# A change to a kernel

A Trainium2 kernel in raw Bass. Each change is traced through the code before it is run; then its result is given, and at the end why.

## The inputs

From the reference program:

~~~python
D_MODEL = 1024
BATCH = 1
SEQ = 256
DEPTH = 2
D_MIX = D_MODEL
SSM_WIDTH = D_MIX // 2
SSM_CH = 16
SSM_GROUPS = SSM_WIDTH // SSM_CH
SSM_STATE = 64
GM_WIDTH = D_MIX - SSM_WIDTH
GM_HEADS = 4
GM_HEAD_DIM = GM_WIDTH // GM_HEADS
GM_CHUNK = 128
D_FF = ((8 * D_MODEL // 3 + 127) // 128) * 128
IN_COLS = SSM_WIDTH + 2 * GM_WIDTH
EPS = 1e-6
DT_MIN = 1e-3
DT_MAX = 1e-1
kernel_name = "hybrid_s5_gmlp_macaron"
_drawn_inputs = setup_inputs
def setup_inputs(seed: int = 0) -> dict:
    key = jax.random.key(seed)
    ks = jax.random.split(key, 26)
    f32 = jnp.float32
    nrm = lambda k, shape, scale: scale * jax.random.normal(k, shape, f32)
    gain = lambda k, shape: 1.0 + 0.05 * jax.random.normal(k, shape, f32)
    n_idx = jnp.arange(SSM_STATE, dtype=f32)
    return {
        "x": jax.random.normal(ks[0], (BATCH, SEQ, D_MODEL), f32),
        "norm_ffn1": gain(ks[1], (DEPTH, D_MODEL)),
        "ffn1_w_in": nrm(ks[2], (DEPTH, D_MODEL, 2 * D_FF), D_MODEL ** -0.5),
        "ffn1_w_out": nrm(ks[3], (DEPTH, D_FF, D_MODEL), D_FF ** -0.5),
        "norm_mix": gain(ks[4], (DEPTH, D_MODEL)),
        "mix_w_in": nrm(ks[5], (DEPTH, D_MODEL, IN_COLS), D_MODEL ** -0.5),
        "ssm_a_re": -0.5 + nrm(ks[6], (DEPTH, SSM_GROUPS, SSM_STATE), 0.01),
        "ssm_a_im": math.pi * n_idx + nrm(ks[7], (DEPTH, SSM_GROUPS, SSM_STATE), 0.01),
        "ssm_log_dt": jax.random.uniform(ks[8], (DEPTH, SSM_GROUPS), f32,
                                         math.log(DT_MIN), math.log(DT_MAX)),
        "ssm_b_re": nrm(ks[9], (DEPTH, SSM_GROUPS, SSM_STATE, SSM_CH), (2 * SSM_CH) ** -0.5),
        "ssm_b_im": nrm(ks[10], (DEPTH, SSM_GROUPS, SSM_STATE, SSM_CH), (2 * SSM_CH) ** -0.5),
        "ssm_c_re": nrm(ks[11], (DEPTH, SSM_GROUPS, SSM_CH, SSM_STATE), (2 * SSM_STATE) ** -0.5),
        "ssm_c_im": nrm(ks[12], (DEPTH, SSM_GROUPS, SSM_CH, SSM_STATE), (2 * SSM_STATE) ** -0.5),
        "ssm_d": nrm(ks[13], (DEPTH, SSM_GROUPS, SSM_CH), 1.0),
        "ssm_glu_w": nrm(ks[14], (DEPTH, SSM_GROUPS, SSM_CH, 2 * SSM_CH), SSM_CH ** -0.5),
        "ssm_glu_b": nrm(ks[15], (DEPTH, SSM_GROUPS, 2 * SSM_CH), 0.02),
        "gm_v_gain": gain(ks[16], (DEPTH, GM_WIDTH)),
        "gm_w_s": nrm(ks[17], (DEPTH, GM_HEADS, GM_CHUNK, GM_CHUNK), 0.5 * GM_CHUNK ** -0.5),
        "gm_b_s": 1.0 + nrm(ks[18], (DEPTH, GM_HEADS, GM_CHUNK), 0.1),
        "gain_ssm_out": gain(ks[19], (DEPTH, SSM_WIDTH)),
        "gain_gm_out": gain(ks[20], (DEPTH, GM_WIDTH)),
        "mix_w_out": nrm(ks[21], (DEPTH, D_MIX, D_MODEL), D_MIX ** -0.5),
        "norm_ffn2": gain(ks[22], (DEPTH, D_MODEL)),
        "ffn2_w_in": nrm(ks[23], (DEPTH, D_MODEL, 2 * D_FF), D_MODEL ** -0.5),
        "ffn2_w_out": nrm(ks[24], (DEPTH, D_FF, D_MODEL), D_FF ** -0.5),
        "norm_final": gain(ks[25], (D_MODEL,)),
    }
def setup_inputs(seed=0):
    import zlib
    import numpy as np
    out = dict(_drawn_inputs(seed))
    spreads = {}
    factors = {'ssm_a_re': 200.0,
     'ssm_glu_b': 2.83,
     'gm_v_gain': 5.142,
     'norm_ffn2': 2.919,
     'ssm_a_im': 26.688,
     'ssm_log_dt': 26.976,
     'ssm_b_re': 35.792,
     'ssm_b_im': 36.144,
     'ssm_c_re': 36.472,
     'ssm_c_im': 36.96}
    for name, (base, spread) in spreads.items():
        noise = np.random.default_rng([zlib.crc32(name.encode()), seed]).standard_normal(out[name].shape)
        drawn = base * np.exp(spread * noise) if base else spread * noise
        out[name] = __import__('jax').numpy.asarray(drawn.astype(out[name].dtype))
    for name, factor in factors.items():
        out[name] = (out[name] * factor).astype(out[name].dtype)
    return out
~~~

## The kernel

This version passes the check below. Parts that the changes do not touch are left out, as marked.

~~~python
import itertools
import math
from contextlib import ExitStack
import numpy as np
import concourse.bass as bass
from concourse import mybir
F32 = mybir.dt.float32
F32R = mybir.dt.float32r
I32 = mybir.dt.int32
ALU = mybir.AluOpType
ACT = mybir.ActivationFunctionType
AXX = mybir.AxisListType.X
DEPTH, L, D, P = 2, 256, 1024, 128
FF = 2816
KT = D // P
FT = FF // P
UB = FF // 256
G, CH, ST = 32, 16, 64
NQ = G // 2
T = 4
NC = L // T
HEADS = 4
EPS = 1e-6
RAW, RING = 3, 4
# ... lines 25 to 27 left out
DN2 = UP2 + 4 * UB
HALVES = DN2 + FT
UPS, DNS = (UP1, UP2), (DN1, DN2)
GAIN_OUT = 3 * KT * DEPTH
# ... lines 32 to 36 left out
HIDDEN_AT = (21, 22, 23, 24, 37, 38, 39, 40, 4 * UB + 5, 4 * UB + 6, 4 * UB + 7)
GROUPS_AT = (11, 16)
SLOT_GM, SLOT_SSM = (4, 5, 6, 7), (0, 1, 4, 5)
ACC_FFN1, ACC_GM, ACC_SSM, ACC_FFN2 = range(4)
END_ROWS = 3
# ... lines 42 to 51 stand in the diff
    return 3 * (4 * l + a)
def norm_no(l, i):
    return 3 * l + i
def banks_of_stages():
    roles, out = (0, 1, 2, 3), {}
    for l in range(DEPTH):
        for stage in ("ffn1", "mix", "ffn2"):
            out[l, stage] = roles
            c0, c1, t0, t1 = roles
            roles = (c1, c0, t0, t1) if stage == "mix" else (t1, c1, c0, t0)
    out[DEPTH, "end"] = roles
    return out
ROLES = banks_of_stages()
FIN = (512, 640)
END_BANK = 2 * ROLES[DEPTH - 1, "ffn2"][0]
def build(nc, a, out):
    stack = ExitStack()
    with stack:
        def sb(name, shape, dt=F32):
            return stack.enter_context(nc.sbuf_tensor(name, shape, dt))
        def sem(name):
            return stack.enter_context(nc.semaphore(name))
        with ExitStack() as first_use:
            h_hi = first_use.enter_context(nc.sbuf_tensor("h_hi", [P, FT, L], F32R))
            h_lo = first_use.enter_context(nc.sbuf_tensor("h_lo", [P, FT, L], F32R))
        u_blk = sb("u_blk", [P, NQ, 2, 32])
        t1 = sb("t1", [P, NQ, NC])
        t2 = sb("t2", [P, NQ, NC])
        t3 = sb("t3", [P, NQ, NC])
        ug = sb("ug", [P, 2, 512])
        vg = sb("vg", [P, 2, 512])
        vn = sb("vn", [P, 2, 512])
        rest = sb("rest", [P, 2 * FT * L - 7 * 1024])
# ... lines 85 to 93 stand in the diff
        x = sb("x", [P, 2, D])
        x_hi = sb("x_hi", [P, KT, L], F32R)
        x_lo = sb("x_lo", [P, KT, L], F32R)
# ... lines 97 to 131 stand in the diff
        gb_raw = sb("gb_raw", [2 * HEADS, P])
        bs_raw = sb("bs_raw", [HEADS, P])
# ... lines 134 to 139 stand in the diff
        vrs = sb("vrs", [P, 8])
        oss = sb("oss", [P, 2])
        oms = sb("oms", [P, 4])
        ors = sb("ors", [P, 4])
        bank = [stack.enter_context(nc.psum_tensor(f"bank{i}", [P, 512], F32)) for i in range(8)]
        raw_full = [sem(f"raw_full{i}") for i in range(RAW)]
        first_full = [sem("first_full0"), sem("first_full1"), sem("first_full2"), sem("first_full3")]
        hi_first, lo_first = sem("hi_first"), sem("lo_first")
        x_full = [sem("x_full0"), sem("x_full1")]
        gain_first = sem("gain_first")
        small_full, c_full, late_full = sem("small_full"), sem("c_full"), sem("late_full")
        gain_full, gfin_full, stored = sem("gain_full"), sem("gfin_full"), sem("stored")
        hi_done, lo_done, half_done = sem("hi_done"), sem("lo_done"), sem("half_done")
        acc_done, x_done = sem("acc_done"), sem("x_done")
        xT_done, xhi_done, xlo_done = sem("xT_done"), sem("xhi_done"), sem("xlo_done")
        sq_done, ms_done, rstd_done = sem("sq_done"), sem("ms_done"), sem("rstd_done")
        sil_done, hid_done, hT_done = sem("sil_done"), sem("hid_done"), sem("hT_done")
        hhi_done, hlo_done = sem("hhi_done"), sem("hlo_done")
        const_done, gain_t, gain_done = sem("const_done"), sem("gain_t"), sem("gain_done")
        pool_chain = sem("pool_chain")
        small_done, bp_done, prep_mm, prep_ev = sem("small_done"), sem("bp_done"), sem("prep_mm"), sem("prep_ev")
        pick_done = sem("pick_done")
        msb_done, ktw_done, tables_done, gw_full = sem("msb_done"), sem("ktw_done"), sem("tables_done"), sem("gw_full")
        ku_done = sem("ku_done")
        zs_done, u_done, e_done = sem("zs_done"), sem("u_done"), sem("e_done")
        rot_done, turn_done, scan_done, un_done = sem("rot_done"), sem("turn_done"), sem("scan_done"), sem("un_done")
        re_done, im_done = sem("re_done"), sem("im_done")
        v_done, vsq_done, vgm_done = sem("v_done"), sem("vsq_done"), sem("vgm_done")
        vss_done, vms_done, vrs_done, vn_done = sem("vss_done"), sem("vms_done"), sem("vrs_done"), sem("vn_done")
        ug_done, s_done, gm_done = sem("ug_done"), sem("s_done"), sem("gm_done")
        y_done, yg_done, yc_done, z_done, sig_done, o_done = (
            sem("y_done"), sem("yg_done"), sem("yc_done"), sem("z_done"), sem("sig_done"), sem("o_done"))
        osq_done, oadd_done, osum_done = sem("osq_done"), sem("oadd_done"), sem("osum_done")
        oss_done, oms_done, ors_done = sem("oss_done"), sem("oms_done"), sem("ors_done")
        yT_done, yhi_done, ylo_done = sem("yT_done"), sem("yhi_done"), sem("ylo_done")
# ... lines 175 to 180 stand in the diff
            return (t1, t2)[h][:].rearrange("p q n -> p (q n)")[:, 0:512]
        def spread(ap, n):
            return ap.unsqueeze(2).broadcast_to([ap.shape[0], ap.shape[1], n])
        def gain_of(l, i, k):
# ... lines 185 to 191 left out
        def hidden_bank(l, j, b):
            c0, _, t0, t1_ = ROLES[l, stage_of(2 * j)]
            if b == UB - 1:
                return bank[2 * c0]
            return bank[2 * (t1_ if b in (2, 3, 6, 7) else t0) + b % 2]
        def gate_bank(l, i, f):
            c0, c1, _, _ = ROLES[l, "mix"]
# ... lines 199 to 205 left out
        def _(sp):
            def room(l, c):
                n = l * HALVES // 2 + c
                if n >= RAW:
                    sp.wait_ge(lo_done, 2 * (n - RAW) + 2)
                return n % RAW
            def load_up(l, j, w_in, b, kk):
                s = room(l, UPS[j] // 2 + (2 * kk + b if l + j == 0 and b < 2 else 2 * b + kk))
                src = w_in[l].rearrange("(t p) m -> p t m", p=P)
                dst = raw[:, s, :].rearrange("p (t g m) -> p t g m", t=4, g=2)
                for g in range(2):
                    c = g * FF + b * 256
                    sp.dma_start(dst[:, :, g, :], src[:, 4 * kk:4 * kk + 4, c:c + 256]).then_inc(raw_full[s], 16)
            def load_first(w_in, b, tiles):
                src = w_in[0].rearrange("(t p) (g m) -> p t g m", p=P, g=2)
                dst = raw[:, b, :].rearrange("p (t g m) -> p t g m", t=4, g=2)
                full = ((first_full[0], first_full[1], first_full[3], raw_full[0]),
                        (first_full[2], first_full[2], raw_full[1], raw_full[1]))[b]
                for t in tiles:
                    sp.dma_start(dst[:, t], src[:, t, :, b * 256:b * 256 + 256]).then_inc(full[t], 32 if b == 0 and t == 3 else 16)
            def load_rows(l, c, w, k):
                s = room(l, c)
                src = w[l, k * P:(k + 2) * P, :].rearrange("(t p) m -> p t m", p=P)
                sp.dma_start(raw[:, s, :].rearrange("p (t m) -> p t m", t=2), src).then_inc(raw_full[s], 32)
            def load_in(l, j, kk):
                s = room(l, IN // 2 + 2 * j + kk)
# ... lines 232 to 237 stand in the diff
                if p == 0:
                    load_up(l, j, w_in, 0, 1)
                    load_up(l, j, w_in, 1, 1)
                for b in range(2 if p == 0 else 0, UB):
                    for kk in range(2):
                        load_up(l, j, w_in, b, kk)
                        if j == 0 and b == 2 and kk == 0:
                            if l == 0:
                                load_gains()
                            else:
                                sp.wait_ge(half_done, half(l, 0))
# ... lines 249 to 252 left out
                        load_late(l)
                    if j == 0 and 5 <= b < 9:
                        load_gate(l, b - 5)
                if p == 2 * DEPTH - 1:
# ... lines 257 to 263 stand in the diff
                for i, name in ((1, "norm_mix"), (2, "norm_ffn2")):
                    small(gain_rows[i * KT * DEPTH:(i + 1) * KT * DEPTH, :],
                          a[name].rearrange("l (t p) -> (l t) p", p=P), gain_full)
                for i, name in enumerate(("gain_ssm_out", "gain_gm_out")):
                    first = GAIN_OUT + i * 4 * DEPTH
                    small(gain_rows[first:first + 4 * DEPTH, :], a[name].rearrange("l (t p) -> (l t) p", p=P), gain_full)
# ... lines 270 to 322 left out
        def _(pe):
            mm = nc.tensor.matmul
            def three(o, hi_a, lo_a, hi_b, lo_b, first, last):
                mm(o, hi_a, hi_b, start=first, stop=False)
                mm(o, hi_a, lo_b, start=False, stop=False)
                return mm(o, lo_a, hi_b, start=False, stop=last)
# ... lines 329 to 336 left out
            def wide_half(l, i, h, hh, first_block, pair):
                s = half(l, h) % RING
                pe.wait_ge(lo_done, half(l, h) + 1)
                for k2 in range(2):
# ... lines 341 to 344 left out
                    for t in range(2):
                        tok = slice(t * P, t * P + P)
                        last = three(bank[2 * pair + t][:, :], x_hi[:, kt, tok], x_lo[:, kt, tok],
# ... lines 348 to 421 left out
            def rows_part(s, a_hi, a_lo, pairs, first, last, parts):
                for c, h in parts:
                    tok = slice(h * P, h * P + P)
# ... lines 425 to 430 left out
            def last_rows(l, h, a_of, pairs, c, t):
                tok, w = slice(t * P, t * P + P), slice(c * 512, c * 512 + 512)
                for q in range(2):
                    s = half(l, h + q) % RING
                    a_hi, a_lo = a_of(q)
                    ins = three(bank[2 * pairs[c] + t][:, :], a_hi[:, tok], a_lo[:, tok],
                                w_hi[:, s, w], w_lo[:, s, w], False, q == 1)
                    if c and t:
                        ins.then_inc(half_done, 1)
                    elif q:
                        ins.then_inc(acc_done, 1)
            def end_rows(l, h, pairs):
                for c, t, n in ((0, 0, 512), (1, 0, 512), (0, 1, 512), (1, 1, 256)):
                    tok, w = slice(t * P, t * P + P), slice(c * 512, c * 512 + n)
                    for q in range(END_ROWS):
                        if c == t == 0:
                            pe.wait_ge(lo_done, half(l, h + q) + 1)
                        s, k = half(l, h + q) % RING, FT - END_ROWS + q
# ... lines 449 to 454 stand in the diff
                          w_hi[:, s, 768:1024], w_lo[:, s, 768:1024], q == 0, q == END_ROWS - 1).then_inc(half_done, 1)
            def stage_end(l, h, a_of, pairs, nxt, prep=None):
                for q in range(2):
                    pe.wait_ge(lo_done, half(l, h + q) + 1)
                last_rows(l, h, a_of, pairs, 0, 0)
                last_rows(l, h, a_of, pairs, 0, 1)
                if prep is not None:
                    pe.wait_ge(prep_ev, prep * PREP + PREP - 1)
                last_rows(l, h, a_of, pairs, 1, 0)
                x_turn(*nxt, 0, 0)
                x_turn(*nxt, 0, 1)
                last_rows(l, h, a_of, pairs, 1, 1)
                if prep is not None:
                    pe.wait_ge(prep_ev, prep * PREP + PREP)
            def prep_turns(p, f, b, t):
# ... lines 470 to 475 left out
                if b == PREP_C:
                    pe.wait_ge(hlo_done, UB * f + 4)
# ... lines 478 to 501 left out
            def prep_groups(p, m, o_w, o_x, o_m):
# ... lines 503 to 513 left out
                for i in range(2):
                    for r in range(2):
                        for q in range(4):
                            n = 2 * m + i
                            ins = mm(o_x[32 * q:32 * q + 32, i * T * CH:(i + 1) * T * CH],
                                     cw[:, r, n * 4 + q, 0, :, :].rearrange("p g c -> p (g c)"),
# ... lines 520 to 525 stand in the diff
                if f == 0:
                    first_blocks()
                for b in range(0 if f else 2, UB):
                    up_block(l, j, b)
                pairs = (t1_, c1)
                if j == 0:
                    pe.wait_ge(prep_ev, l * PREP + 2)
                pe.wait_ge(hid_done, 2 * UB * f + 2 * (UB - 2) + 2)
# ... lines 534 to 539 stand in the diff
                    if k == 1:
                        for b in range(8, UB):
                            hidden_turn(l, j, b)
                        if j == 0:
                            prep_ws(l, bank[2 * c0 + 1])
                    if j == 0 and k in GROUPS_AT:
                        m = GROUPS_AT.index(k)
                        if m == 0:
                            pe.wait_ge(hlo_done, UB * f + UB)
                        prep_groups(l, m, (bank[2 * c0], bank[2 * c0 + 1]), bank[2 * t0 + 1], bank[2 * t0])
                    if j == 0 and k == FT - 3:
                        pe.wait_ge(prep_ev, l * PREP + PREP - 1)
                        m_turn(bank[2 * t0]).then_inc(prep_mm, 1)
                pe.wait_ge(hlo_done, UB * f + UB)
# ... lines 554 to 559 left out
            def in_block(l, b, part):
                c0, c1, t0, t1_ = ROLES[l, "mix"]
                for hh in part:
                    wide_half(l, 1, IN + 4 * b + hh, hh, b == 0, (c0, c1, c0)[b])
            def mix(l):
                c0, c1, t0, t1_ = ROLES[l, "mix"]
# ... lines 566 to 668 left out
                for c in range(2):
                    for t in range(2):
                        tok, w = slice(t * P, t * P + P), slice(c * 512, c * 512 + 512)
# ... lines 672 to 675 left out
                for k in range(2):
                    out_rows(4 + k, SLOT_SSM[k], 5 + k, (c1, c0), k == 0, False).then_inc(half_done, 1)
# ... lines 678 to 695 left out
            for l in range(DEPTH):
                ffn(l, 0)
                mix(l)
                ffn(l, 1)
# ... lines 700 to 705 stand in the diff
                if l == DEPTH:
# ... lines 707 to 712 stand in the diff
                    act.wait_ge(raw_full[s], (n // 2 // RAW + 1) * 32)
                if n >= RING:
                    act.wait_ge(half_done, n - RING + 1)
                A(w_hi[:, n % RING, :], raw[:, s, (n % 2) * 1024:(n % 2) * 1024 + 1024], ACT.Copy).then_inc(hi_done, 1)
            def x_split(l, i, c, tiles=range(4)):
                pair = ROLES[l, stage_of(i)][2 + c]
                for j in tiles:
                    k = 4 * c + j
                    act.wait_ge(xT_done, 4 * norm_no(l, i) + k // 2 + 1)
                    A(x_hi[:, k, :], turned(pair, j), ACT.Copy, scale=gain_of(l, i, k)).then_inc(xhi_done, 1)
            def squares(l, i, c, t):
                if l + i == 0:
                    act.wait_ge(x_full[c], 16 * T)
# ... lines 726 to 740 left out
            def first_in():
# ... lines 742 to 751 left out
                A(w_hi[:, 1, 0:512], raw[:, 0, 1024:1536], ACT.Copy).then_inc(hi_first, 1)
                act.wait_ge(raw_full[0], 32)
                A(w_hi[:, 1, 512:1024], raw[:, 0, 1536:2048], ACT.Copy).then_inc(hi_done, 1)
# ... lines 755 to 762 left out
            def gate(l, j, b):
                f = 2 * l + j
                pair = ROLES[l, stage_of(2 * j)][b % 2]
                act.wait_ge(half_done, half(l, UPS[j] + last_half(f, b)) + 1)
                if b == 0:
                    act.wait_ge(rstd_done, norm_no(l, 2 * j) + 1)
                if b > 1:
                    act.wait_ge(hid_done, 2 * UB * f + 2 * (b - 2) + 2)
                for t in range(2):
                    A(sil[:, b % 2, t, :], bank[2 * pair + t][:, 0:256], ACT.Silu,
# ... lines 773 to 780 stand in the diff
            def prep_c(p, o):
                act.wait_ge(prep_mm, p * PREP + 2)
                A(cd[:, 0, 0].rearrange("p q c -> p (q c)"), o[:, 0:256], ACT.Copy)
                A(cd[:, 0, 1].rearrange("p q c -> p (q c)"), o[:, 256:512], ACT.Copy, scale=-1.0).then_inc(prep_ev, 1)
            def prep_ws(p, o):
                act.wait_ge(prep_mm, p * PREP + 3)
                A(ws_t[:].rearrange("p i (j n) -> p i j n", j=T),
                  o.rearrange("p (i n j) -> p i j n", i=HEADS, j=T), ACT.Copy).then_inc(prep_ev, 1)
            def pick_rows():
                act.wait_ge(const_done, 1)
                for b in range(2):
                    A(eb[:, NQ - 1, b, 0:4 * CH].rearrange("p (a c) -> p a c", a=4),
                      ident[:].rearrange("p (a b c) -> p b a c", a=4, b=2)[:, b], ACT.Copy,
                      accum_out=pick[:, b:b + 1]).then_inc(pick_done, 1)
            def m_copy(m, o_m):
                for b in range(2):
                    ins = A(m_sb[:, m * 8:m * 8 + 8, CH * b:CH * b + CH].rearrange("p (a g) c -> p a g c", a=4),
                            o_m[:, 0:2 * P].rearrange("p (a b g c) -> p b a g c", a=4, b=2, g=2)[:, b], ACT.Copy,
                            scale=pick[:, b:b + 1])
                return ins
            def prep_groups(p, m, o_w, o_x, o_m):
                act.wait_ge(prep_mm, p * PREP + 4 + m)
                act.wait_ge(pick_done, 2)
                for i in range(2):
                    q = 8 * m + 4 * i
                    for b in range(2):
                        A(eb[:, q + b:q + 4:2], o_w[i].rearrange("p (k a m) -> p a k m", k=2, a=2), ACT.Copy,
                          scale=pick[:, b:b + 1])
                if m:
                    m_copy(m - 1, o_m)
                A(m_raw[:].rearrange("p i (s b c) -> p (i s) b c", s=T, b=2),
                  o_x[:, 0:2 * T * CH].rearrange("p (s c) -> p s c", s=2 * T).unsqueeze(2).broadcast_to([P, 2 * T, 2, CH]),
                  ACT.Copy).then_inc(prep_ev, 1)
            def ffn(l, j):
                f = 2 * l + j
                c0, c1, t0, t1_ = ROLES[l, stage_of(2 * j)]
                if f == 0:
                    first_in()
                else:
                    norm_in(l, 2 * j, UPS[j])
                for h in range(4 if f else 5, 4 * UB + FT + 2):
# ... lines 822 to 829 stand in the diff
                            A(gains[:, KT * DEPTH:GAINS], bank[2 * t1_ + 1][:, KT * DEPTH:GAINS],
                              ACT.Copy).then_inc(gain_done, 1)
                        if h == 4 * PREP_SMALL + 5:
                            prep_small(l, bank[2 * t1_])
                            if f == 0:
                                pick_rows()
                        if h == 4 * PREP_C + 7:
                            prep_c(l, bank[2 * t1_ + 1])
                        if h == 4 * UB + 8:
                            prep_ws(l, bank[2 * c0 + 1][:, :])
                        if h - 4 * UB - 3 in GROUPS_AT:
                            prep_groups(l, GROUPS_AT.index(h - 4 * UB - 3),
                                        (bank[2 * c0][:, :], bank[2 * c0 + 1][:, :]), bank[2 * t0 + 1], bank[2 * t0])
                        if h - 4 * UB - 3 == FT - 3:
                            act.wait_ge(prep_mm, l * PREP + PREP)
                            m_copy(1, bank[2 * t0]).then_inc(prep_ev, 1)
            def mix(l):
                c0, c1, t0, t1_ = ROLES[l, "mix"]
# ... lines 848 to 874 left out
                for t in range(2):
                    act.wait_ge(vrs_done, l * 2 + t + 1)
                    act.wait_ge(vgm_done, l * 2 + t + 1)
                    for i in range(HEADS):
                        w = slice(i * P, i * P + P)
                        A(vn[:, t, w], vg[:, t, w], ACT.Copy,
                          scale=vrs[:, t * HEADS + i:t * HEADS + i + 1]).then_inc(vn_done, 1)
# ... lines 882 to 911 left out
                for i in range(HEADS):
                    act.wait_ge(o_done, l * 4 + i + 1)
                    A(x_hi[:, SLOT_SSM[i], :], by_channel(t1, i), ACT.Copy,
                      scale=gain_out_of(l, 0, i)).then_inc(yhi_done, 1)
# ... lines 916 to 949 left out
            A(root[:, 1:2], ssq[:, 0:1], ACT.Sqrt, bias=ms_c[:, 1:2]).then_inc(root_done, 1)
            end_scale(1)
            ov = out[0].rearrange("(h n j) d -> h j n d", j=T, n=32)
            act.wait_ge(fin_done[1], 2)
            for j in range(2, T):
                act.dma_start(ov[1, j], x[32 * j:32 * j + 32, 1, :]).then_inc(stored, 16)
        @block.vector
        def _(dve):
            TT, TS, STT = nc.vector.tensor_tensor, nc.vector.tensor_scalar, nc.vector.scalar_tensor_tensor
            def split(l, h):
                if h >= HALVES:
                    l, h = l + 1, h - HALVES
                if l == DEPTH:
# ... lines 963 to 971 stand in the diff
                else:
                    dve.wait_ge(acc_done, sums(l, acc) + 2 * c + t + 1)
                xb = x[:, t, c * 512:c * 512 + 512]
                STT(xb, bank[2 * pair + t][:, :], scale, xb, ALU.mult, ALU.add).then_inc(x_done, 1)
            def x_rest(l, i, k):
                pair = ROLES[l, stage_of(i)][2 + k // 4]
                dve.wait_ge(xhi_done, 8 * norm_no(l, i) + k // 2 * 2 + 2)
                STT(x_lo[:, k, :], turned(pair, k % 4), gain_of(l, i, k), x_hi[:, k, :].bitcast(F32),
                    ALU.mult, ALU.subtract).then_inc(xlo_done, 1)
            def mean(n, t0=0, t1=2):
                STT(ms_c[:, t0:t1], ssq[:, t0:t1], EPS, ssq[:, 2 + t0:2 + t1], ALU.add, ALU.add).then_inc(ms_done, 1)
# ... lines 983 to 988 stand in the diff
                x_rest(l, i, 0)
                residual(before, acc, pairs[1], last_half, 1, 0, scales[0])
                residual(before, acc, pairs[1], last_half, 1, 1, scales[1])
                x_rest(l, i, 1)
# ... lines 993 to 1000 left out
            def first_tile(t, lo):
                c = t % 2 * 512
                TT(w_lo[:, t // 2, c:c + 512], raw[:, 0, t * 512:t * 512 + 512],
                   w_hi[:, t // 2, c:c + 512].bitcast(F32), ALU.subtract).then_inc(lo, 1)
            def first_in():
# ... lines 1006 to 1016 left out
                dve.wait_ge(hi_done, 2)
# ... lines 1018 to 1025 left out
            def hidden(l, j, b):
                f = 2 * l + j
                pair = ROLES[l, stage_of(2 * j)][b % 2]
                if b == 0:
                    dve.wait_ge(rstd_done, norm_no(l, 2 * j) + 1)
                if b > 3:
                    dve.wait_ge(hT_done, UB * f + b - 3)
                for t in range(2):
                    dve.wait_ge(sil_done, 2 * UB * f + 2 * b + t + 1)
# ... lines 1035 to 1044 stand in the diff
                    first_in()
                elif j == 0:
                    norm_in(l, 0, UPS[j], ACC_FFN2, (0.5, 0.5), DN2 + FT - 1)
                else:
                    norm_in(l, 2, UPS[j], ACC_SSM, (ors[:, 2:3], ors[:, 3:4]), OUT + KT - 1)
                for h in range(4 if f else 5, 4 * UB + FT + 1):
# ... lines 1051 to 1058 stand in the diff
                for h in range(4, 7):
                    split(l, IN + h)
                for h in range(2):
                    dve.wait_ge(zs_done, l * 4 + 2 * h + 2)
                    nc.vector.transpose(u_blk[:, :, h, :], zs(h).rearrange("p (q c) -> p q c", c=32)).then_inc(u_done, 1)
# ... lines 1064 to 1066 left out
                def turn_in(hf):
                    q = slice(8 * hf, 8 * hf + 8)
                    e_re, e_im = (bank[2 * t + hf][:, :].rearrange("p (q n) -> p q n", n=NC) for t in (t0, t1_))
                    dve.wait_ge(e_done, l * 2 + hf + 1)
                    TT(t1[:, q, :], e_re, cosn[:, q, :], ALU.mult).then_inc(rot_done, 1)
                    TT(t3[:, q, :], e_im, sinn[:, q, :], ALU.mult).then_inc(rot_done, 1)
                    TT(t2[:, q, :], e_im, cosn[:, q, :], ALU.mult).then_inc(rot_done, 1)
                    TT(h_re[:, q, 1:NC + 1], e_re, sinn[:, q, :], ALU.mult).then_inc(rot_done, 1)
# ... lines 1075 to 1130 left out
                for i in range(HEADS):
                    dve.wait_ge(yhi_done, l * 8 + 4 + i + 1)
                    dve.wait_ge(o_done, l * 4 + i + 1)
                    STT(x_lo[:, SLOT_SSM[i], :], by_channel(t1, i), gain_out_of(l, 0, i),
                        x_hi[:, SLOT_SSM[i], :].bitcast(F32), ALU.mult, ALU.subtract).then_inc(ylo_done, 1)
# ... lines 1136 to 1143 left out
                TS(oms[:, 2:4], bank[2 * t1_][:, 0:2], -1.0 / 512, EPS, ALU.mult, ALU.add).then_inc(oms_done, 1)
# ... lines 1145 to 1149 left out
            end = ROLES[DEPTH, "end"]
            def end_residual(c, t):
                w = slice(c * 512, c * 512 + 512)
                STT(x[:, t, w], bank[2 * end[c] + t][:, :], 0.5, x[:, t, w], ALU.mult, ALU.add).then_inc(x_done, 1)
            def end_gain(t, n, c0, c1):
                dve.wait_ge(x_done, residuals(DEPTH - 1, ACC_FFN2) + n)
# ... lines 1156 to 1161 stand in the diff
            end_residual(1, 0)
            end_gain(0, 2, 512, 1024)
            dve.wait_ge(sq_done, 12 * DEPTH + 2)
            mean(3 * DEPTH, 0, 1)
# ... lines 1166 to 1168 left out
            STT(x[:, 0, 0:512], x[:, 0, 0:512], rstd_c[:, 0:1], gfin[:, 0:512], ALU.mult, ALU.mult).then_inc(fin_done[0], 1)
            dve.wait_ge(acc_done, first_sum + 4)
            end_residual(1, 1)
            dve.wait_ge(half_done, half(DEPTH - 1, DN2 + FT - 1) + 1)
            dve.wait_ge(x_done, residuals(DEPTH - 1, ACC_FFN2) + 4)
            STT(x[:, 1, 768:1024], bank[END_BANK][:, 0:256], 0.5, x[:, 1, 768:1024], ALU.mult, ALU.add).then_inc(x_done, 1)
            end_gain(1, 4, 512, 768)
            dve.wait_ge(sq_done, 12 * DEPTH + 4)
            STT(ms_c[:, 1:2], ssq[:, 1:2], EPS, ssq[:, 3:4], ALU.add, ALU.add).then_inc(ms_part, 1)
# ... lines 1178 to 1185 left out
        def _(pool):
# ... lines 1187 to 1253 left out
            def prep_rest(p):
# ... lines 1255 to 1320 left out
                def pairs(ap):
# ... lines 1322 to 1430 left out
~~~

## The check

Each version is built for the chip and then run in the instruction-level simulator with its race detector on. The run must end, and the outputs must be finite and agree with the reference within bounds. A version can fail by a data race, a semaphore race, a deadlock, NaN or inf, wrong values, a read of memory that it has not written, or a refusal by the build. The simulator fills memory that was never written with NaN and refuses most reads of bytes that still belong to an earlier tile.

## Change 1, to the kernel above

~~~diff
--- before.py
+++ after.py
@@ -42,10 +42,19 @@
 FIRST = ((0, 0), (0, 1), (1, 0), (1, 1), (0, 2), (0, 3), (1, 2), (1, 3))
 def last_half(p, b):
     return 5 if p == b == 0 else 4 * b + 3
+SEVEN = (4, 5, 7, 8)
+N7 = len(SEVEN)
+FOLD_AT = 4 * UB + 2 * SEVEN[-1] + 5
+S3, S1, S2, S4 = range(4)
+T1, T3, T2, T4 = range(4)
+B11, B22, B21 = range(3)
 GATES_AT = [{last_half(p, b) + 4: b for b in range(UB)} for p in range(2 * DEPTH)]
 QUADRANT = (0, 2, 1, 3)
 def half(l, h):
     return l * HALVES + h
+def seven_of(h):
+    slot = (h - DN2) // 2
+    return SEVEN.index(slot) if h >= DN2 and slot in SEVEN else None
 def residuals(l, a):
     return 4 * (4 * l + a)
 def sums(l, a):
@@ -85,9 +94,31 @@
         with ExitStack() as first_use:
             bp = first_use.enter_context(nc.sbuf_tensor("bp", [P, 2, NQ // 2, T, 2, CH], F32))
             b_raw = first_use.enter_context(nc.sbuf_tensor("b_raw", [P, 2, NQ, CH], F32))
-        h_re = sb("h_re", [P, NQ, NC + 1])
-        h_im = sb("h_im", [P, NQ, NC + 1])
-        pad = sb("pad", [P, (10240 - 8 * NQ * (NC + 1)) // 4])
+        with ExitStack() as second_use:
+            h_re = second_use.enter_context(nc.sbuf_tensor("h_re", [P, NQ, NC + 1], F32))
+            h_im = second_use.enter_context(nc.sbuf_tensor("h_im", [P, NQ, NC + 1], F32))
+        hs_hi = sb("hs_hi", [P, 5, 512], F32R)
+        with ExitStack() as first_use:
+            cw = first_use.enter_context(nc.sbuf_tensor("cw", [P, 2, NQ, T + 1, 2, CH], F32))
+            eb = first_use.enter_context(nc.sbuf_tensor("eb", [P, NQ, 2, P], F32))
+            kt_w = first_use.enter_context(nc.sbuf_tensor("kt_w", [P, NQ, T, 32], F32))
+            cosn = first_use.enter_context(nc.sbuf_tensor("cosn", [P, NQ, NC], F32))
+            sinn = first_use.enter_context(nc.sbuf_tensor("sinn", [P, NQ, NC], F32))
+            decay = first_use.enter_context(nc.sbuf_tensor("decay", [P, NQ, NC], F32))
+            gw = first_use.enter_context(nc.sbuf_tensor("gw", [P, HEADS, 2, P], F32))
+            ws_raw = first_use.enter_context(nc.sbuf_tensor("ws_raw", [P, HEADS, P], F32))
+            vgain = first_use.enter_context(nc.sbuf_tensor("vgain", [P, 512], F32))
+            m_sb = first_use.enter_context(nc.sbuf_tensor("m_sb", [P, NQ, 32], F32))
+            m_raw = first_use.enter_context(nc.sbuf_tensor("m_raw", [P, 2, P], F32))
+            pt1 = first_use.enter_context(nc.sbuf_tensor("pt1", [P, NQ * 32], F32))
+            pt2 = first_use.enter_context(nc.sbuf_tensor("pt2", [P, NQ * 32], F32))
+        s_hi = sb("s_hi", [P, 2, 2048], F32R)
+        s_lo = sb("s_lo", [P, 2, 2048], F32R)
+        hs_lo = sb("hs_lo", [P, 5, 512], F32R)
+        sums_b = sb("sums_b", [P, 2, 2048])
+        gfin = sb("gfin", [P, D])[:, :]
+        xg = [sb("xg0", [P, D]), sb("xg1", [P, D])]
+        a21 = sb("a21", [P, 2, P])
         raw = sb("raw", [P, RAW, 2048])
         w_hi = sb("w_hi", [P, RING, 1024], F32R)
         w_lo = sb("w_lo", [P, RING, 1024], F32R)
@@ -97,35 +128,20 @@
         sil = sb("sil", [P, 2, 2, 256])
         hid = sb("hid", [P, 4, 2, 256])
         junk = [sil[:, t].rearrange("p h m -> p (h m)") for t in range(2)]
-        cw = sb("cw", [P, 2, NQ, T + 1, 2, CH])
-        eb = sb("eb", [P, NQ, 2, P])
-        gfin = eb[:, 0:4].rearrange("p q r m -> p (q r m)")
-        kt_w = sb("kt_w", [P, NQ, T, 32])
-        cosn = sb("cosn", [P, NQ, NC])
-        sinn = sb("sinn", [P, NQ, NC])
-        decay = sb("decay", [P, NQ, NC])
-        gw = sb("gw", [P, HEADS, 2, P])
-        ws_raw = sb("ws_raw", [P, HEADS, P])
         ws_p = cosn[:].rearrange("p q n -> p (q n)")[:, 0:HEADS * P].rearrange("p (i s) -> p i s", i=HEADS)
         ws_t = ws_raw
-        vgain = sb("vgain", [P, 512])
         ident = sb("ident", [P, P])
         neg_half = sb("neg_half", [P, 1])
         root = sb("root", [P, 2])
         neg_one = sb("neg_one", [P, 1])
         gain_rows = ws_p[0:GAINS, 0, :]
         gains = sb("gains", [P, GAINS])
-        xg = [eb[:, 4 + 4 * t:8 + 4 * t].rearrange("p q r m -> p (q r m)") for t in range(2)]
         ssq = sb("ssq", [P, 4])
         ms_c = sb("ms_c", [P, 2])
         rstd_c = sb("rstd_c", [P, 2])
         pick = sb("pick", [P, 2])
-        m_sb = sb("m_sb", [P, NQ, 32])
-        m_raw = sb("m_raw", [P, 2, P])
         cd = bp[:, 0].rearrange("p a s b c -> p (a s b c)").rearrange(
             "p (e r q c) -> p e r q c", e=2, r=2, c=CH)
-        pt1 = sb("pt1", [P, NQ * 32])
-        pt2 = sb("pt2", [P, NQ * 32])
         spk = decay[0:16].rearrange("p q n -> p (q n)")[:, 0:4 * P].rearrange("p (i m) -> p i m", i=4)
         c_raw = pt1[:].rearrange("p (i q m) -> p i q m", i=2, q=2)
         sraw = sb("sraw", [16, 34])
@@ -134,6 +150,7 @@
         bs_p = sb("bs_p", [HEADS, P])
         sv = sb("sv", [P, 76])
         sc = sb("sc", [P, 36, NQ])
+        sums_a = sc[:].rearrange("p i q -> p (i q)")[:, 0:512].rearrange("p (i m) -> p i m", m=P)
         ki = sb("ki", [P, 2 * NQ], I32)
         vss = sb("vss", [P, 8])
         vms = sb("vms", [P, 8])
@@ -175,6 +192,8 @@
         fin_done = [sem("fin_done0"), sem("fin_done1")]
         xg_done, xg_pool, ms_part = sem("xg_done"), sem("xg_pool"), sem("ms_part")
         root_done = sem("root_done")
+        a21_done, sa_done, sahi_done, salo_done = sem("a21_done"), sem("sa_done"), sem("sahi_done"), sem("salo_done")
+        sb_done, p1_done, fold_done = sem("sb_done"), sem("p1_done"), sem("fold_done")
         def by_channel(t, i):
             return t[:].rearrange("p a b -> p (a b)")[:, i * L:i * L + L]
         def zs(h):
@@ -232,6 +251,12 @@
                 col = (0, 1024, 512)[j]
                 src = a["mix_w_in"][l, kk * 512:kk * 512 + 512, col:col + 512].rearrange("(t p) m -> p t m", p=P)
                 sp.dma_start(raw[:, s, :].rearrange("p (t m) -> p t m", t=4), src).then_inc(raw_full[s], 32)
+            def load_seven(l, c, w, k):
+                s = room(l, c)
+                src = w[l, k * P:(k + 2) * P, :].rearrange("(t p) m -> p t m", p=P)
+                dst = raw[:, s, :].rearrange("p (t c m) -> p t c m", t=2, c=2)
+                for c in range(2):
+                    sp.dma_start(dst[:, :, 1 - c, :], src[:, :, c * 512:c * 512 + 512]).then_inc(raw_full[s], 16)
             def load_ffn(l, j):
                 w_in, w_out = (a["ffn1_w_in"], a["ffn2_w_in"])[j], (a["ffn1_w_out"], a["ffn2_w_out"])[j]
                 p = 2 * l + j
@@ -257,7 +282,10 @@
                     sp.wait_ge(half_done, half(l, UP2))
                     sp.dma_start(gfin, a["norm_final"].unsqueeze(0).broadcast_to([P, D])).then_inc(gfin_full, 16)
                 for k in range(0, FT, 2):
-                    load_rows(l, (DNS[j] + k) // 2, w_out, k)
+                    if j and k // 2 in SEVEN:
+                        load_seven(l, (DNS[j] + k) // 2, w_out, k)
+                    else:
+                        load_rows(l, (DNS[j] + k) // 2, w_out, k)
             def small(dst, src, full=small_full):
                 sp.dma_start(dst, src).then_inc(full, 16)
             def load_gains():
@@ -449,6 +477,7 @@
                         ins = three(bank[2 * pairs[c] + t][:, 0:n], h_hi[:, k, tok], h_lo[:, k, tok],
                                     w_hi[:, s, w], w_lo[:, s, w], False, q == END_ROWS - 1)
                     ins.then_inc(acc_done, 1)
+                pe.wait_ge(p1_done, l + 1)
                 for q in range(END_ROWS):
                     s, k = half(l, h + q) % RING, FT - END_ROWS + q
                     three(bank[END_BANK][:, 0:256], h_hi[:, k, P:2 * P], h_lo[:, k, P:2 * P],
@@ -520,6 +549,38 @@
                                      bp[:, r, 2 * n + q // 2, :, q % 2, :],
                                      start=r == 0, stop=r == 1, tile_position=(0, 32 * q))
                 ins.then_inc(prep_mm, 1)
+            def seven_rows(l, i, h, k, pairs, extra):
+                s, n = half(l, h) % RING, (l * N7 + i) % 2
+                a_hi, a_lo = [], []
+                for kk in range(2):
+                    for t in range(2):
+                        tok = slice(t * P, t * P + P)
+                        a_hi.append(h_hi[:, k + kk, tok])
+                        a_lo.append(h_lo[:, k + kk, tok])
+                a11, _, a12, a22 = range(4)
+                for q in range(4):
+                    a_hi.append(hs_hi[:, i, q * P:q * P + P])
+                    a_lo.append(hs_lo[:, i, q * P:q * P + P])
+                def product(o, a_, b_hi, b_lo, first, last):
+                    return three(o, a_hi[a_], a_lo[a_], b_hi, b_lo, first, last)
+                def plain(b):
+                    w = slice(b * 512, b * 512 + 512)
+                    return w_hi[:, s:s + 2, :].rearrange("p s m -> p (s m)")[:, w], w_lo[:, s:s + 2, :].rearrange("p s m -> p (s m)")[:, w]
+                def summed(b):
+                    w = slice(b * 512, b * 512 + 512)
+                    return s_hi[:, n, w], s_lo[:, n, w]
+                first, last = i == 0, i == N7 - 1
+                c11, c12, c21 = bank[2 * pairs[0]], bank[2 * pairs[1]], bank[2 * pairs[0] + 1]
+                p1, p5, p6, p7 = extra
+                pe.wait_ge(lo_done, half(l, h) + 1)
+                product(p1[:, :], a11, *plain(B11), first, last)
+                product(c12[:, :], 4 + S4, *plain(B22), False, False)
+                product(c11[:, :], a12, *plain(B21), False, False).then_inc(half_done, 1)
+                pe.wait_ge(lo_done, half(l, h) + 2)
+                product(p5[:, :], 4 + S1, *summed(T1), first, last)
+                product(p7[:, :], 4 + S3, *summed(T3), first, last)
+                product(p6[:, :], 4 + S2, *summed(T2), first, last)
+                product(c21[:, :], a22, *summed(T4), False, False).then_inc(half_done, 1)
             def ffn(l, j):
                 f = 2 * l + j
                 c0, c1, t0, t1_ = ROLES[l, stage_of(2 * j)]
@@ -534,6 +595,13 @@
                 end = f == 2 * DEPTH - 1
                 for k in range(FT - (END_ROWS if end else 2)):
                     h = DNS[j] + k
+                    if j and k // 2 in SEVEN:
+                        if k % 2 == 0:
+                            i = SEVEN.index(k // 2)
+                            pe.wait_ge(hlo_done, UB * f + UB)
+                            pe.wait_ge(salo_done, l * N7 + i + 1)
+                            seven_rows(l, i, h, k, pairs, (bank[2 * c0], bank[2 * c0 + 1], bank[2 * t0], bank[2 * t0 + 1]))
+                        continue
                     pe.wait_ge(hlo_done, UB * f + k // 2 + 1)
                     pe.wait_ge(lo_done, half(l, h) + 1)
                     rows_half(half(l, h) % RING, h_hi[:, k, :], h_lo[:, k, :], pairs, k == 0, False).then_inc(half_done, 1)
@@ -700,6 +768,19 @@
         @block.scalar
         def _(act):
             A = nc.scalar.activation
+            def seven_hi(l, h, n, s):
+                i = seven_of(h)
+                m = l * N7 + i
+                if h % 2 == 0:
+                    act.wait_ge(raw_full[s], (n // 2 // RAW + 1) * 32)
+                    act.wait_ge(half_done, n - RING + 2)
+                    A(w_hi[:, n % RING:n % RING + 2, :].rearrange("p s m -> p (s m)")[:, 0:1536], raw[:, s, 512:2048],
+                      ACT.Copy).then_inc(hi_done, 1)
+                else:
+                    act.wait_ge(sb_done, 3 * m + 3)
+                    if m > 1:
+                        act.wait_ge(half_done, half((m - 2) // N7, DN2 + 2 * SEVEN[(m - 2) % N7] + 1) + 1)
+                    A(s_hi[:, m % 2, :], sums_b[:, m % 2, :], ACT.Copy).then_inc(hi_done, 1)
             def split(l, h):
                 if h >= HALVES:
                     l, h = l + 1, h - HALVES
@@ -707,6 +788,9 @@
                     return
                 n = half(l, h)
                 s = (n // 2) % RAW
+                if seven_of(h) is not None:
+                    seven_hi(l, h, n, s)
+                    return
                 if n == 2:
                     act.wait_ge(first_full[2], 32)
                 elif n % 2 == 0 or n == 3:
@@ -773,8 +857,20 @@
                       scale=rstd_c[:, t:t + 1]).then_inc(sil_done, 1)
             def hidden_hi(l, j, b):
                 act.wait_ge(hT_done, UB * (2 * l + j) + b + 1)
+                if j and b in SEVEN:
+                    m = l * N7 + SEVEN.index(b)
+                    act.wait_ge(sa_done, 3 * m)
+                    A(a21[:, 0, :], hidden_bank(l, j, b)[:, P:2 * P], ACT.Copy)
+                    A(a21[:, 1, :], hidden_bank(l, j, b)[:, P:2 * P], ACT.Copy, scale=-1.0).then_inc(a21_done, 1)
                 A(h_hi[:, 2 * b:2 * b + 2, :].rearrange("p k c -> p (k c)"), hidden_bank(l, j, b)[:, :],
                   ACT.Copy).then_inc(hhi_done, 1)
+            def sums_hi(l, b):
+                m = l * N7 + SEVEN.index(b)
+                act.wait_ge(sa_done, 3 * m + 3)
+                A(hs_hi[:, m % N7, :], sums_a.rearrange("p i m -> p (i m)"), ACT.Copy).then_inc(sahi_done, 1)
+            def first_product(l, j):
+                act.wait_ge(half_done, half(l, DN2 + 2 * SEVEN[-1] + 1) + 1)
+                A(sums_b[:, 0, 0:512], bank[2 * ROLES[l, "ffn2"][0]][:, :], ACT.Copy, scale=0.5).then_inc(p1_done, 1)
             def prep_small(p, o):
                 act.wait_ge(prep_mm, p * PREP + 1)
                 A(sv[:, :], o[:, 0:76], ACT.Copy).then_inc(prep_ev, 1)
@@ -822,8 +918,12 @@
                     if h in GATES_AT[f]:
                         gate(l, j, GATES_AT[f][h])
                     split(l, UPS[j] + h)
+                    if j and h - 1 in HIDDEN_AT and HIDDEN_AT.index(h - 1) in SEVEN:
+                        sums_hi(l, HIDDEN_AT.index(h - 1))
                     if h in HIDDEN_AT:
                         hidden_hi(l, j, HIDDEN_AT.index(h))
+                    if j and h == FOLD_AT:
+                        first_product(l, j)
                     if j == 0:
                         if f == 0 and h == 4 * PREP_SMALL + 5:
                             act.wait_ge(gain_t, 2)
@@ -963,9 +1063,32 @@
                     return
                 n = half(l, h)
                 s = (n // 2) % RAW
+                if seven_of(h) is not None:
+                    seven_lo(l, h, n, s)
+                    return
                 dve.wait_ge(hi_done, n + 1)
                 TT(w_lo[:, n % RING, :], raw[:, s, (n % 2) * 1024:(n % 2) * 1024 + 1024],
                    w_hi[:, n % RING, :].bitcast(F32), ALU.subtract).then_inc(lo_done, 1)
+            def seven_lo(l, h, n, s):
+                i = seven_of(h)
+                m = l * N7 + i
+                q = sums_b[:, m % 2, :].rearrange("p (i m) -> p i m", i=4)
+                if h % 2 == 0:
+                    b12 = raw[:, s, 0:512]
+                    plain = raw[:, s, 512:2048].rearrange("p (i m) -> p i m", i=3)
+                    dve.wait_ge(raw_full[s], (n // 2 // RAW + 1) * 32)
+                    TT(q[:, 0:2, :], b12.unsqueeze(1).broadcast_to([P, 2, 512]), plain[:, 0:2, :], ALU.subtract).then_inc(sb_done, 1)
+                    dve.wait_ge(sb_done, 3 * m + 1)
+                    TT(q[:, T2, :], plain[:, B22, :], q[:, T1, :], ALU.subtract).then_inc(sb_done, 1)
+                    dve.wait_ge(sb_done, 3 * m + 2)
+                    TT(q[:, T4, :], plain[:, B21, :], q[:, T2, :], ALU.subtract).then_inc(sb_done, 1)
+                    dve.wait_ge(hi_done, n + 1)
+                    TT(w_lo[:, n % RING:n % RING + 2, :].rearrange("p s m -> p (s m)")[:, 0:1536], raw[:, s, 512:2048],
+                       w_hi[:, n % RING:n % RING + 2, :].rearrange("p s m -> p (s m)")[:, 0:1536].bitcast(F32),
+                       ALU.subtract).then_inc(lo_done, 1)
+                else:
+                    dve.wait_ge(hi_done, n + 1)
+                    TT(s_lo[:, m % 2, :], sums_b[:, m % 2, :], s_hi[:, m % 2, :].bitcast(F32), ALU.subtract).then_inc(lo_done, 1)
             def residual(l, acc, pair, last_half, c, t, scale):
                 if c and t:
                     dve.wait_ge(half_done, half(l, last_half) + 1)
@@ -983,6 +1106,8 @@
             def norm_in(l, i, h, acc, scales, last_half):
                 pairs = ROLES[l, stage_of(i)]
                 before = l - 1 if i == 0 else l
+                if acc == ACC_FFN2:
+                    dve.wait_ge(fold_done, 8 * before + 8)
                 residual(before, acc, pairs[0], last_half, 0, 0, scales[0])
                 residual(before, acc, pairs[0], last_half, 0, 1, scales[1])
                 split(l, h + 1)
@@ -1035,10 +1160,41 @@
                     STT(hid[:, b % 4, t, :], bank[2 * pair + t][:, 256:512], rstd_c[:, t:t + 1], sil[:, b % 2, t, :],
                         ALU.mult, ALU.mult).then_inc(hid_done, 1)
             def hidden_lo(l, j, b):
+                if j and b in SEVEN:
+                    m = l * N7 + SEVEN.index(b)
+                    tiles = hidden_bank(l, j, b)[:, :].rearrange("p (i m) -> p i m", i=4)
+                    dve.wait_ge(a21_done, m + 1)
+                    TT(sums_a[:, 0:2, :], tiles[:, 0:4:3, :], a21[:, :, :], ALU.subtract).then_inc(sa_done, 1)
+                    dve.wait_ge(sa_done, 3 * m + 1)
+                    TT(sums_a[:, S2, :], sums_a[:, S1, :], tiles[:, 0, :], ALU.subtract).then_inc(sa_done, 1)
+                    dve.wait_ge(sa_done, 3 * m + 2)
+                    TT(sums_a[:, S4, :], tiles[:, 2, :], sums_a[:, S2, :], ALU.subtract).then_inc(sa_done, 1)
                 dve.wait_ge(hhi_done, UB * (2 * l + j) + b + 1)
                 TT(h_lo[:, 2 * b:2 * b + 2, :].rearrange("p k c -> p (k c)"), hidden_bank(l, j, b)[:, :],
                    h_hi[:, 2 * b:2 * b + 2, :].rearrange("p k c -> p (k c)").bitcast(F32),
                    ALU.subtract).then_inc(hlo_done, 1)
+            def sums_lo(l, b):
+                m = l * N7 + SEVEN.index(b)
+                dve.wait_ge(sahi_done, m + 1)
+                TT(hs_lo[:, m % N7, :], sums_a.rearrange("p i m -> p (i m)"), hs_hi[:, m % N7, :].bitcast(F32),
+                   ALU.subtract).then_inc(salo_done, 1)
+            def fold(l, j):
+                c0, c1, t0, t1_ = ROLES[l, "ffn2"]
+                p5, p6, p7 = bank[2 * c0 + 1], bank[2 * t0], bank[2 * t0 + 1]
+                p1, u2, u3 = (sums_b[:, 0, i * 512:i * 512 + 512] for i in range(3))
+                xb = [[x[:, t, c * 512:c * 512 + 512] for c in range(2)] for t in range(2)]
+                n = 8 * l
+                dve.wait_ge(p1_done, l + 1)
+                STT(u2, p6[:, :], 0.5, p1, ALU.mult, ALU.add).then_inc(fold_done, 1)
+                STT(xb[0][1], p5[:, :], 0.5, xb[0][1], ALU.mult, ALU.add).then_inc(fold_done, 1)
+                STT(xb[1][1], p5[:, :], 0.5, xb[1][1], ALU.mult, ALU.add).then_inc(fold_done, 1)
+                TT(xb[0][0], xb[0][0], p1, ALU.add).then_inc(fold_done, 1)
+                dve.wait_ge(fold_done, n + 4)
+                STT(u3, p7[:, :], -0.5, u2, ALU.mult, ALU.add).then_inc(fold_done, 1)
+                TT(xb[0][1], xb[0][1], u2, ALU.add).then_inc(fold_done, 1)
+                dve.wait_ge(fold_done, n + 5)
+                TT(xb[1][0], xb[1][0], u3, ALU.add).then_inc(fold_done, 1)
+                TT(xb[1][1], xb[1][1], u3, ALU.add).then_inc(fold_done, 1)
             def ffn(l, j):
                 f = 2 * l + j
                 if f == 0:
@@ -1051,8 +1207,12 @@
                     if h in GATES_AT[f]:
                         hidden(l, j, GATES_AT[f][h])
                     split(l, UPS[j] + h)
+                    if j and h - 1 in HIDDEN_AT and HIDDEN_AT.index(h - 1) in SEVEN:
+                        sums_lo(l, HIDDEN_AT.index(h - 1))
                     if h in HIDDEN_AT:
                         hidden_lo(l, j, HIDDEN_AT.index(h))
+                    if j and h == FOLD_AT:
+                        fold(l, j)
             def mix(l):
                 c0, c1, t0, t1_ = ROLES[l, "mix"]
                 norm_in(l, 1, IN, ACC_FFN1, (0.5, 0.5), DN1 + FT - 1)
@@ -1156,6 +1316,7 @@
                 TT(xg[t][:, c0:c1], x[:, t, c0:c1], gfin[:, c0:c1], ALU.mult).then_inc(xg_done, 1)
             dve.wait_ge(gfin_full, 16)
             first_sum = sums(DEPTH - 1, ACC_FFN2)
+            dve.wait_ge(fold_done, 8 * DEPTH)
             dve.wait_ge(acc_done, first_sum + 1)
             end_residual(0, 0)
             dve.wait_ge(acc_done, first_sum + 2)
~~~

### Trace

1. Hunks in order.
   - Constants: `SEVEN=(4,5,7,8)`, `N7=4`, `FOLD_AT=44+16+5=65`, the block indices, `seven_of`.
   - SBUF layout: `h_re`/`h_im` sit in a closed stack under `hs_hi`. `cw`…`pt2` sit in a closed stack under `s_hi`, `s_lo`, `hs_lo`, `sums_b`, `gfin`, `xg`, `a21`. `sums_a` is a view of `sc`.
   - Seven new semaphores.
   - SP: `load_seven` replaces `load_rows` for the chosen chunks.
   - PE: a `p1_done` wait in `end_rows`; `seven_rows`, with extra banks `2*c0`, `2*c0+1`, `2*t0`, `2*t0+1`.
   - ACT: `seven_hi`, the `a21` copies in `hidden_hi`, `sums_hi`, `first_product`.
   - DVE: `seven_lo`, sums in `hidden_lo`, `sums_lo`, `fold`, and `fold_done` waits in `norm_in` and at the end.

2. Space. `bp` is 8192 B and `b_raw` 2048 B, 10240 together. `h_re` and `h_im` take 8320, and `hs_hi` is 5*512*4 = 10240, the old `pad` total. The second region held 20480+16384+8192+3*4096+4096+2048+2048+2048+1024+2048+2048 = 72704 B. The new tenants are 16384+16384+10240+16384+4096+8192+1024 = 72704 B. There is no growth. `sums_a` needs 512 of the 576 floats in `sc`.

3. Do the overlays destroy live data? `gfin` covers the second half of `gw` and `ws_raw`; its DMA waits for `half_done` at `half(l, UP2)`, after the mix matmuls. For layer 1 the printed SP line is `sp.wait_ge(half_done, half(l, 0))`, which needs every half of layer 0. The last of those comes after `x_turn`, which needs residuals that follow `fold_done`. Whether Pool clears zero blocks of `cw` or `kt_w` only once stands in lines left out, so no finding is drawn there.

4. Is the block algebra right? `load_seven` puts column half c in position 1-c, so raw holds B12, B11, B22, B21, and `raw[512:2048]` is B11, B22, B21, matching `range(3)`. The sums are T1=B12-B11, T3=B12-B22, T2=B22-T1, T4=B21-T2. For A, tiles 0 and 3 are A11 and A22. Minus `[A21, -A21]` they give S3=A11-A21 and S1=A21+A22; then S2=S1-A11 and S4=A12-S2. `p7` has the opposite sign to the Winograd product and is folded with -0.5. `c21` receives A22*(B21-T2), also the right sign. `fold` adds p1 to x00, p5+u2 to x01, u3 to x10, p5+u3 to x11. The identity closes.

5. Ring and raw counts. For h even, `seven_hi` fills two slots and waits `half_done >= n-RING+2`, so halves n-4 and n-3 are finished. PE posts the first `half_done` after all three plain products, so both slots may be reused. `s_hi` for m=2 waits for the odd half of m=0. `raw_full` gets 16+16=32, as the wait expects. `room` waits for both `lo_done` counts, so DVE's reads of raw are covered. All of these hold.

6. `sb_done`: for m=0 DVE waits 1, then 2, and ACT waits 3; for m=3 the values are 10, 11, 12. Each same-engine read after write has its wait. `fold_done` rises 4+1+1+2=8 per layer, and the waits n+4, n+5 and 8 fit.

7. Can it stall? PE at k=8 needs `hlo_done` for all 11 blocks. The last `hidden_lo` is at h=51, when DN2+7 has been split, which needs only `half_done` through DN2+3. `sums_lo` for slots 4, 5, 7, 8 runs at h=38, 39, 41, 50, before k=8 needs h=52 and 53. `first_product` at h=65 waits for half DN2+17, whose splits were issued by h=61. No cycle appears.

8. Extra banks. `p1` to `p7` start with `first` at i=0, after `hlo_done` UB*f+UB, so the hidden turns in t0 and c0 have been read. The next `x_turn` reuses c0 and t0, but needs `x_done`, posted after `fold`. In `end_rows` the bank `2*c0` waits for `p1_done`. Closed.

9. Operands. Each TT or STT has at most one PSUM input: `tiles` with `a21`, `p6` with `p1` in SBUF. Legal.

10. Which engines read the hidden bank at once? ACT issues, in order: `A(a21[:, 0, :], hidden_bank...)`; then `A(a21[:, 1, :], ...).then_inc(a21_done, 1)`; then `A(h_hi[:, 2*b:2*b+2, :]..., hidden_bank(l, j, b)[:, :]).then_inc(hhi_done, 1)`. DVE does `dve.wait_ge(a21_done, m + 1)` and then `TT(sums_a[:, 0:2, :], tiles[:, 0:4:3, :], ...)`, with `tiles` the same bank. The wait for `hhi_done` comes only after the three sums.

11. Take l=0, b=4, m=0: the bank is `2*t0`. When `a21_done` reaches 1, ACT's next instruction is the 512-column read of `bank[2*t0]`, with nothing to wait for. DVE wakes on the same event and reads columns 0-127 and 384-511 of that bank, on the same 128 partitions. The S2 and S4 instructions read it again. No semaphore puts the ACT copy before or after these TTs, and the overlap is the natural timing. The same holds for b=5, 7 and 8.

12. Are two reads harmless? The Trainium skill's PSUM page says that two different engines on one bank and quadrant collide, ScalarE read with VectorE read included. Colliding readers mostly get wrong data, and the hardware does not arbitrate. Before the change DVE read this bank only after `hhi_done`. The printed `x_rest` also waits for `k // 2 * 2 + 2`, for an even k more than tile k alone needs, which keeps DVE off a bank until ACT has finished both of its tiles. The gate pair separates by bank through `sil_done` for each t. So this suspicion does not close.

13. Elsewhere ACT and DVE are kept apart: `first_product` reads `2*c0` while DVE waits for `p1_done`, and `fold` then reads three other banks.

14. Weighing: algebra, space, counts and progress hold. The fault is the unordered ACT and DVE access to one PSUM bank in `hidden_hi`/`hidden_lo`, met first at b=4 of layer 0's second FFN and likely on every schedule. Doubt remains over whether the detector flags read against read; hidden Pool lines are a lesser risk. The forecast is a PSUM bank conflict.

Verdict before the run: it fails with a data race (chance of passing: 35 in 100).

### Result

The version failed with a data race.

~~~text
PsumBankConflict: PSUM bank conflict (core 0): DVE READ(bank0) and the earlier Activation READ(bank0) both use PSUM bank 0, partitions 0-31, and nothing orders them: the earlier instruction is Activation instruction #293 and engine DVE is only synchronized with Activation instructions through #292.
Prior Instruction I-6372 : ACT Activation out=[dt.float32r@h_hi_set+2048:[[5632, 128], [1, 512]]] in=[dt.float32@bank0_set:[[512, 128], [1, 512]], 0, 1, 0] func=ActivationFunctionType.Copy  update:S[hhi_done]++1
Current Instruction I-7773 : DVE TensorTensor wait:S[a21_done]>=1 out=[dt.float32@sc_set:[[576, 128], [1, 256]]] in=[dt.float32@bank0_set:[[512, 128], [384, 2], [1, 128]], dt.float32@a21_set:[[256, 128], [1, 256]]] op=AluOpType.subtract  update:S[sa_done]++1
~~~

## Trying a fix

Steps 10 to 12 found it: Activation instruction #293, I-6372, is the `h_hi` copy of bank 0, and I-7773 is the first sums TT, admitted by `a21_done` alone. DVE must have `hhi_done` before its first bank read.

~~~diff
--- before.py
+++ after.py
@@ -1161,4 +1161,5 @@
                         ALU.mult, ALU.mult).then_inc(hid_done, 1)
             def hidden_lo(l, j, b):
+                dve.wait_ge(hhi_done, UB * (2 * l + j) + b + 1)
                 if j and b in SEVEN:
                     m = l * N7 + SEVEN.index(b)
@@ -1170,5 +1171,4 @@
                     dve.wait_ge(sa_done, 3 * m + 2)
                     TT(sums_a[:, S4, :], tiles[:, 2, :], sums_a[:, S2, :], ALU.subtract).then_inc(sa_done, 1)
-                dve.wait_ge(hhi_done, UB * (2 * l + j) + b + 1)
                 TT(h_lo[:, 2 * b:2 * b + 2, :].rearrange("p k c -> p (k c)"), hidden_bank(l, j, b)[:, :],
                    h_hi[:, 2 * b:2 * b + 2, :].rearrange("p k c -> p (k c)").bitcast(F32),
~~~

ACT's last read of the hidden bank raises `hhi_done`, so all three sums and the `h_lo` TT now follow it, for every b. The count is unchanged, and `a21_done` still guards `a21`. The ACT copy waits on none of these sums, so no cycle forms, and no space changes. What remains is a fault that the conflict hid, most likely an overlay of `sc` or of the old tables against Pool lines left out. Chance of passing: 77 in 100.

The patched version failed with a data race.

~~~text
RaceCondition: Single-core race (core 0)
WRITE(sc) without proper synchronization with prior op READ(sc) which is DVE instruction #266, but this WRITE is only synchronized with DVE instructions through #263.
Prior Instruction I-7783 : DVE TensorTensor wait:S[sahi_done]>=1 out=[dt.float32r@hs_lo_set:[[2560, 128], [1, 512]]] in=[dt.float32@sc_set:[[576, 128], [1, 512]], dt.float32@hs_hi_set:[[2560, 128], [1, 512]]] op=AluOpType.subtract  update:S[salo_done]++1
Current Instruction I-7786 : DVE TensorTensor wait:S[a21_done]>=2 out=[dt.float32@sc_set:[[576, 128], [1, 256]]] in=[dt.float32@bank1_set:[[512, 128], [384, 2], [1, 128]], dt.float32@a21_set:[[256, 128], [1, 256]]] op=AluOpType.subtract  update:S[sa_done]++1
~~~

### A second try, on top of the first

The first fault is gone: the sums of b=4 pass, and a race that it hid shows. `sa_done` of S4 is DVE #263, and the `h_lo` TT, the split at h=38 and `sums_lo` follow, so #266 is `sums_lo` for b=4, I-7783, which reads all of `sums_a`. I-7786, waiting `a21_done` >= 2, is the first sum of b=5 and overwrites the same bytes in `sc`. Through `sahi_done` DVE knows only its instructions up to #263; queue order does not count. Step 6 checked such waits for `sb_done` and `fold_done`, not here. The change's single `sums_a` needs a wait for `salo_done` >= m before the first sum. In `seven_lo` the reuse of `sums_b` is ordered: `room` makes the load wait for the `lo_done` of three chunks earlier, which is m-2.

~~~diff
--- before.py
+++ after.py
@@ -1166,4 +1166,5 @@
                     tiles = hidden_bank(l, j, b)[:, :].rearrange("p (i m) -> p i m", i=4)
                     dve.wait_ge(a21_done, m + 1)
+                    dve.wait_ge(salo_done, m)
                     TT(sums_a[:, 0:2, :], tiles[:, 0:4:3, :], a21[:, :, :], ALU.subtract).then_inc(sa_done, 1)
                     dve.wait_ge(sa_done, 3 * m + 1)
~~~

`sums_lo` raises `salo_done` once per chosen block, so count m means that all m earlier reads of `sums_a` are done; m=0 waits for zero. Each increment comes from an instruction earlier in DVE's own queue, so the wait cannot stall. The later sums already wait on `sa_done`. The waits in `seven_lo` and `fold` recount cleanly, leaving layer 1's reuse of `sc` and the overlaid tables by left-out Pool lines as the main doubt. Chance of passing: 73 in 100.

The patched version passed the check.

The pass confirms both waits in the simulator; the patched version was not run on a chip. They cure both faults, giving up the overlap of the sums with the `h_hi` copy. `a21_done` is now redundant behind `hhi_done`. "which is m-2" fits m=2, 3, 6 and 7; for m=4 and 5, m-2 lies further back and is covered too. Both forecasts guessed at left-out Pool lines; the second fault was DVE's own.

## Why change 1 failed

The deciding rule is in the Trainium skill's PSUM page: two engines on one bank and quadrant conflict, reads against reads included. A chip could be harmed as well, where the two reads overlap in time: that page reports an error and mostly wrong data for colliding ScalarE and VectorE reads. In the original kernel `hidden_lo` read the bank only after `hhi_done`.

The second rule is that the race check does not take DVE's queue order as proof that an earlier read is finished before a later DVE write to the same bytes. A wait that covers the reader's completion, directly or through another engine, or an explicit drain has to stand between them. The run shows this second fault as the race check's; no run here shows a chip writing those bytes before `sums_lo` has read them. The original kernel had no `sums_a`; the change reuses one copy of it for each chosen block, so the first sum of a block needs the previous `sums_lo` to be counted.

The trace in hindsight. Steps 10 and 11 decided the first fault, and step 12 supplied the rule for two reads. The first run settles the doubt in step 14 over whether the detector flags read against read.

The trace did not examine reuse of `sums_a` between `sums_lo` and the next block's sums. Step 6 checked same-engine reads after writes, not a write after a read, so step 14's single fault was one too few.

Step 3 left open a question about left-out Pool lines and drew no finding from them; its `x_turn` ordering and that in step 8 also rest partly on left-out lines. The patched version shows no failure from these in the simulator.

To carry over. When a change lets two different engines access one PSUM bank and quadrant, check that waits put each access of one before or after each access of the other, even if both sides only read. A semaphore raised by an intermediate copy does not order the accesses that follow that copy. When one scratch buffer serves several blocks, check also that its next write is ordered by waits after every earlier read of those bytes, even on the same engine.
